# A change to a kernel

A Trainium2 kernel in Tile. Each change is traced through the code before it is run; then its result is given, and at the end why.

## The inputs

From the reference program:

~~~python
D_MODEL = 1024
BATCH = 1
SEQ = 2048
DEPTH = 1
DEC_BATCH = 8
DEC_SEQ = 16
PAST_LEN = 128
CHUNK = 64
GDN_HEADS = 4
GDN_HEAD_DIM = 128
GDN_WIDTH = GDN_HEADS * GDN_HEAD_DIM
SC_WIDTH = D_MODEL - GDN_WIDTH
GDN_CONV = 4
SC_CONV = 3
D_FF = -(-8 * D_MODEL // (3 * 256)) * 256
EPS = 1e-6
OFF_QKV = 3 * GDN_WIDTH
OFF_Z = OFF_QKV + GDN_WIDTH
OFF_B = OFF_Z + GDN_HEADS
OFF_A = OFF_B + GDN_HEADS
OFF_SB = OFF_A + SC_WIDTH
OFF_SC = OFF_SB + SC_WIDTH
IN_DIM = OFF_SC + SC_WIDTH
kernel_name = 'hybrid_gdn_shortconv_stream_step'
_drawn_inputs = setup_inputs
def setup_inputs(seed: int = 0) -> dict:
    key = jax.random.key(seed)
    ks = jax.random.split(key, 24)
    f32 = jnp.float32
    def nrm(k, shape, scale):
        return jax.random.normal(k, shape, f32) * scale
    def gain(k, shape):
        return 1.0 + 0.02 * jax.random.normal(k, shape, f32)
    dt = jnp.exp(jax.random.uniform(ks[9], (DEPTH, GDN_HEADS), f32, np.log(1e-3), np.log(1e-1)))
    return {
        'x_prompt': nrm(ks[0], (BATCH, SEQ, D_MODEL), 1.0),
        'x_sample': nrm(ks[1], (DEC_BATCH, DEC_SEQ, D_MODEL), 1.0),
        'cache_gdn_conv': nrm(ks[2], (DEPTH, DEC_BATCH, GDN_CONV - 1, 3 * GDN_WIDTH), 1.0),
        'state_gdn': nrm(ks[3], (DEPTH, DEC_BATCH, GDN_HEADS, GDN_HEAD_DIM, GDN_HEAD_DIM), 0.05),
        'cache_sc_conv': nrm(ks[4], (DEPTH, DEC_BATCH, SC_CONV - 1, SC_WIDTH), 1.0),
        'norm_mix_pre': gain(ks[5], (DEPTH, D_MODEL)),
        'w_in': nrm(ks[6], (DEPTH, D_MODEL, IN_DIM), D_MODEL ** -0.5),
        'conv_qkv_w': nrm(ks[7], (DEPTH, GDN_CONV, 3 * GDN_WIDTH), GDN_CONV ** -0.5),
        'a_log': jnp.log(jax.random.uniform(ks[8], (DEPTH, GDN_HEADS), f32, 1.0, 16.0)),
        'dt_bias': dt + jnp.log(-jnp.expm1(-dt)),
        'gdn_norm_w': gain(ks[10], (DEPTH, GDN_HEAD_DIM)),
        'conv_sc_w': nrm(ks[11], (DEPTH, SC_CONV, SC_WIDTH), SC_CONV ** -0.5),
        'w_o': nrm(ks[12], (DEPTH, D_MODEL, D_MODEL), D_MODEL ** -0.5),
        'norm_mix_post': gain(ks[13], (DEPTH, D_MODEL)),
        'norm_ffn_pre': gain(ks[14], (DEPTH, D_MODEL)),
        'w_gate': nrm(ks[15], (DEPTH, D_MODEL, D_FF), D_MODEL ** -0.5),
        'w_up': nrm(ks[16], (DEPTH, D_MODEL, D_FF), D_MODEL ** -0.5),
        'w_down': nrm(ks[17], (DEPTH, D_FF, D_MODEL), D_FF ** -0.5),
        'norm_ffn_post': gain(ks[18], (DEPTH, D_MODEL)),
    }
def setup_inputs(seed=0):
    import zlib
    import numpy as np
    out = dict(_drawn_inputs(seed))
    spreads = {}
    factors = {'gdn_norm_w': 5.744, 'norm_mix_post': 3.327, 'norm_ffn_pre': 3.429, 'norm_ffn_post': 5.037}
    for name, (base, spread) in spreads.items():
        noise = np.random.default_rng([zlib.crc32(name.encode()), seed]).standard_normal(out[name].shape)
        drawn = base * np.exp(spread * noise) if base else spread * noise
        out[name] = __import__('jax').numpy.asarray(drawn.astype(out[name].dtype))
    for name, factor in factors.items():
        out[name] = (out[name] * factor).astype(out[name].dtype)
    return out
~~~

## The kernel

This version passes the check below. Parts that the changes do not touch are left out, as marked.

~~~python
from contextlib import ExitStack
import numpy as np
import concourse.bass as bass
import concourse.tile as tile
from concourse import mybir
from concourse._compat import with_exitstack
F32 = mybir.dt.float32
F32R = mybir.dt.float32r
BF16 = mybir.dt.bfloat16
AF = mybir.ActivationFunctionType
ALU = mybir.AluOpType
PSUM = bass.MemoryType.PSUM
DRAM = bass.MemoryType.DRAM
P = 128
D = 1024
KD = D // P
# ... lines 17 to 19 left out
NT = 17
# ... lines 21 to 23 left out
EPS = 1e-6
NEG = -1.0e30
GROUPS = [[0, 1, 2, 3], [4, 5, 6, 7], [8, 9, 10], [11, 12, 16], [13, 14, 15]]
PLACE = {t: (gi, i) for gi, g in enumerate(GROUPS) for i, t in enumerate(g)}
MAXT = max(len(g) for g in GROUPS)
W1 = MAXT * P
WF = max(W1, 2 * P + NS * (LS + 3))
# ... lines 31 to 36 left out
PLAN = {0: (13, 19, 21, 25, 31, 34, 38, 51, (66, 68, 70), 75),
# ... lines 38 to 47 left out
NR, NKV, NACC = 3, 2, 3
# ... lines 49 to 59 left out
FCHUNKS = [range(0, 4), range(4, 8), range(8, 12), range(12, 16), range(16, 22)]
# ... lines 61 to 70 left out
    same = (i[:, None] // LS) == (i[None, :] // LS)
# ... lines 72 to 103 left out
):
    nc = tc.nc
    V, A, G, T = nc.vector, nc.scalar, nc.gpsimd, nc.tensor
    const = ctx.enter_context(tc.tile_pool(name="const", bufs=1))
# ... lines 108 to 126 left out
    neghalf = const.tile([P, 4 * MAXT], F32, name="neghalf")
    V.memset(neghalf, -0.5)
    def rstd(small, ss, n, scale, eps, tag):
        m = small.tile([P, n], F32, tag=tag[0] + "m", name=tag + "m")
        V.tensor_scalar(out=m, in0=ss, scalar1=scale, scalar2=eps, op0=ALU.mult, op1=ALU.add)
        r = small.tile([P, n], F32, tag=tag + "r", name=tag + "r")
        G.tensor_tensor(out=r, in0=m, in1=neghalf[:, :n], op=ALU.pow)
        return r
# ... lines 135 to 140 left out
    with ExitStack() as ph:
        psd = ps_p.enter_context(tc.tile_pool(name="psd", bufs=NPD, space=PSUM))
        pst = ps_p.enter_context(tc.tile_pool(name="pst", bufs=NPT, space=PSUM))
        gp = ph.enter_context(tc.tile_pool(name="gdn", bufs=1))
        wk = ph.enter_context(tc.tile_pool(name="wk", bufs=1))
        small = ph.enter_context(tc.tile_pool(name="small", bufs=2))
# ... lines 147 to 158 left out
        half = gp.tile([P, 4 * MAXT], F32, name="half")
# ... lines 160 to 169 left out
        cp = inner.enter_context(tc.tile_pool(name="cp", bufs=2))
# ... lines 171 to 206 left out
        def x_rows_load(tiles, i, nx):
            if not i:
                nx["ss"] = small.tile([P, 2 * MAXT], F32, tag="xss", name="xss")
                nx["hi"], nx["lo"], nx["xk"] = [], [], []
            nx["xt"] = []
            for q in range(2):
                xt = cp.tile([P, W1], F32, tag="x", name="xt")
# ... lines 214 to 216 left out
        def x_rows(i, nx):
            for q, xt in enumerate(nx["xt"]):
                acc = nx["ss"][:, q * MAXT + i:q * MAXT + i + 1]
                with tc.issue_after(mark["A"].ins):
                    A.activation(xt, xt, AF.Square, accum_out=acc)
        def x_factors(tiles, nx):
            n = len(tiles)
            ss = nx["ss"]
# ... lines 225 to 258 left out
                mark["rest"] = V.tensor_tensor(out=wl[:, c], in0=wr[:, c], in1=wh[:, c].bitcast(F32), op=ALU.subtract)
# ... lines 260 to 286 left out
        def flush(ins=None):
# ... lines 288 to 292 left out
        def conv_qkv(tiles, ci, ps, dst, rb):
# ... lines 294 to 297 left out
            acc = cp.tile([P, WF], F32, tag="acc", name="acc", bufs=NACC)
# ... lines 299 to 314 left out
            mark["V"] = taps(acc[:, :f], lambda d: R[:, d:d + f], w, 4)
            def silu():
                mark["A"] = A.activation(dst[:, :pc], acc[:, :pc], AF.Silu)
                if npr < n:
                    A.activation(sl(dst[:, pc:c]), segments(acc, pc, 0, 3 + LS)[:, :, 3:], AF.Silu)
            held_silu.append(silu)
            if rb is not None:
# ... lines 322 to 327 left out
        def sumsq(ps, n, ss, h):
            sq = cp.tile([P, W1], F32, tag="cs", name="sq")
            A.activation(sq[:, :n * P], ps[:, :n * P], AF.Square)
            V.tensor_reduce(out=ss[:, :4 * n].rearrange("p (t h) -> p h t", h=H)[:, h], in_=sq[:, :n * P].rearrange("p (t d) -> p t d", d=P),
                            axis=AX.X, op=ALU.add)
        def sm(nm, w=4 * MAXT):
            return small.tile([P, w], F32, tag=nm, name=nm)
        def finish_block(j, ps, g):
            tiles, n, rb = g["tiles"], g["n"], g["rb"]
# ... lines 337 to 339 left out
            if kind == "k":
                o = gp.tile([P, W1], F32, tag="kT", name="kT", bufs=H)
                conv_qkv(tiles, 4 + h, ps, o, rb)
                g["kT"].append(o)
# ... lines 344 to 348 left out
            if kind == "q":
                o = gp.tile([P, W1], F32, tag="qT", name="qT", bufs=H)
                conv_qkv(tiles, h, ps, o, rb)
                g["qT"].append(o)
# ... lines 353 to 356 left out
            if kind == "v":
                raw = cp.tile([P, W1], F32, tag="vraw", name="vraw", bufs=NKV)
                conv_qkv(tiles, 8 + h, ps, raw, rb)
                def later():
                    _, t3 = turned(raw, n)
                    for i in range(n):
                        A.activation(g["vt"][:, h, i], t3[:, i], AF.Copy, scale=g["rt"][:, 4 * i + h:4 * i + h + 1])
                return later
            if kind == "z":
                src = ps[:, :c]
                if rb is not None:
# ... lines 368 to 373 left out
            if kind == "C":
                g["cs"] = cs = cp.tile([P, W1], F32, tag="cs", name="cs")
                if rb is None:
# ... lines 377 to 379 left out
            if kind == "H":
                cs = g["cs"]
                g["acc"] = acc = cp.tile([P, WF], F32, tag="acc", name="acc", bufs=NACC)
                u = cp.tile([P, 3 + WF], F32, tag="R", name="u", bufs=NR)
                f = pc
                G.tensor_copy(u[:, 0:2], shist[:, h, :])
                V.tensor_mul(u[:, 2:2 + pc], cs[:, :pc], ps[:, :pc])
                G.tensor_copy(shist[:, h, :], u[:, pc:pc + 2])
# ... lines 388 to 393 left out
                mark["A"] = A.activation(acc[:, :f], u[:, 2:2 + f], AF.Copy, scale=w[:, 2:3])
                mark["V"] = taps(acc[:, :f], lambda d: u[:, d:d + f], w, 3)
            if kind == "B":
                acc = g["acc"]
                last = h == 3 and g["gi"] + 1 == len(GROUPS)
                yo = wk.tile([P, W1], F32, tag="ye", name="yo") if last else cp.tile([P, W1], F32, tag="cs", name="yo")
                V.tensor_mul(yo[:, :pc], acc[:, :pc], ps[:, :pc])
                if pc < c:
                    V.tensor_mul(v(yo), segments(acc, pc, 0, 2 + LS)[:, :, 2:], v(ps))
                if rb is not None:
                    V.tensor_mul(yo[:, :c], yo[:, :c], rb[:, :c])
                if last:
                    last_stores.append((mixs[g["gi"]][:, h, :], yo[:, :c]))
                else:
                    nc.scalar.dma_start(out=mixs[g["gi"]][:, h, :], in_=yo[:, :c])
        def gate_matmuls(hi, lo, n, ks=range(KD), ps=None):
            ps = ps or bank()
            for k in ks:
                for v in (hi, lo):
                    T.matmul(ps[:16, :n * P], wba[:, k, :], v[k][:, :n * P], start=(k == 0 and v is hi), stop=(k == KD - 1 and v is lo))
            return ps
        def gate_parts(nx, n):
# ... lines 416 to 422 left out
            A.activation(bsb[:, :c], ps[:, :c], AF.Identity, scale=gsct[:, 0:1], bias=gbia[:, 0:1])
            nx["bsb"] = bsb
        def gate_products(g, ps):
# ... lines 426 to 429 left out
            A.activation(bsb[:, :c], src, AF.Identity, scale=gsct[:16, 0:1], bias=gbia[:16, 0:1])
            g["bsb"] = bsb
        def gate_rates(g):
            n, bsb = g["n"], g["bsb"]
            ps = bank()
            w = 16 if g["rb"] is not None else P
# ... lines 436 to 445 left out
            else:
                V.tensor_reduce(out=y3, in_=ps[:, :P * n].rearrange("p (t q c) -> p t c q", q=4, c=32)[:, :, 0:8], axis=AX.X, op=ALU.add)
            V.tensor_scalar_max(mx[:, :m], yv[:, :m], 0.0)
            V.scalar_tensor_tensor(ab[:, :m], yv[:, :m], -1.0, yv[:, :m], op0=ALU.mult, op1=ALU.max)
            A.activation(e[:, :m], ab[:, :m], AF.Exp, scale=-1.0)
            V.tensor_scalar_add(u[:, :m], e[:, :m], 1.0)
            A.activation(l[:, :m], u[:, :m], AF.Ln)
            V.scalar_tensor_tensor(cr[:, :m], u[:, :m], -1.0, e[:, :m], op0=ALU.add, op1=ALU.subtract)
# ... lines 454 to 462 left out
        def gate_sums(g):
# ... lines 464 to 480 left out
            with tc.issue_after(A.activation(tl[:, :m], tl[:, :m], AF.Exp).ins):
# ... lines 482 to 487 left out
                A.activation(sb[:, :m].rearrange("p (t h) -> p t h", h=H), g["sp3"][:, :n, 0:4], AF.Exp, scale=-1.0)
# ... lines 489 to 502 left out
        def decay_mask(g, i):
            dt, nG, t = g["dt"], g["nG"], g["tiles"][i]
            with tc.issue_after(mark["V"].ins):
                for h in range(H):
                    V.scalar_tensor_tensor(dt[:, i, h, :], dt[:, i, h, :], nG[:, 4 * i + h:4 * i + h + 1],
                                           neg_s if t == SAMPLE else neg_p, op0=ALU.add, op1=ALU.add)
            if i + 1 == g["n"]:
                A.activation(dt[:, :i + 1], dt[:, :i + 1], AF.Exp)
        def decay_scale(g, i):
            dt = g["dt"][:, i]
            V.tensor_mul(dt, dt, bc(g["c2"][:, 4 * i:4 * i + 4]))
        def key_norms(g):
            m = 4 * g["n"]
            ssk, c2, rt = g["ssk"], sm("c2"), sm("rt")
            V.tensor_scalar_add(ssk[:, :m], ssk[:, :m], EPS)
            G.tensor_tensor(out=rt[:, :m], in0=ssk[:, :m], in1=half[:, :m], op=ALU.pow)
            V.reciprocal(c2[:, :m], ssk[:, :m])
            V.tensor_mul(c2[:, :m], c2[:, :m], g["beta"][:, :m])
            V.tensor_mul(g["tl"][:, :m], g["tl"][:, :m], c2[:, :m])
            g.update(c2=c2, rt=rt)
        def pair_keys(g, i):
            c = slice(i * P, (i + 1) * P)
# ... lines 525 to 528 left out
        def pair_queries(g, i):
            c = slice(i * P, (i + 1) * P)
# ... lines 531 to 534 left out
        def solve_load(g):
# ... lines 536 to 538 left out
            with tc.issue_after(wloads[-1].ins):
                nc.sync.dma_start(out=Ts, in_=half_eye)
            pk = wk.tile([P, H, P], F32, tag="kl", name="pk").rearrange("p h c -> p (h c)").rearrange("p (i x) -> p i x", i=32)
            if n < MAXT:
                G.memset(pk, 0.0)
            if g["npr"] < n:
                G.memset(U[:, g["npr"]], 0.0)
            for b in range(4):
                r = slice(32 * b, 32 * b + 32)
# ... lines 548 to 566 left out
        def level_a(g):
            n, npr, ud, td = g["n"], g["npr"], g["ud"], g["td"]
            ps = bank()
            for i in range(npr):
                for h in range(H):
                    q = (4 * i + h) * 32
                    for b in (0, 64):
                        r1, r2 = slice(b, b + 32), slice(b + 32, b + 64)
                        T.matmul(ps[r2, q:q + 32], AU[r1, i, h, r2], td[r1, i, h, :], start=True, stop=True)
# ... lines 576 to 578 left out
            with tc.issue_after(ins.ins):
                for b in range(2):
                    r = slice(32 * b, 32 * b + 32)
                    A.copy(AU[r, :npr, :, r], td[r, :npr])
                for b in range(4):
                    r = slice(32 * b, 32 * b + 32)
                    (V.tensor_copy if g["gi"] else A.copy)(U[r, :n, :, r], ud[r, :n])
            g["xs"] = xs
        def level_b(g):
            npr, ud, xs = g["npr"], g["ud"], g["xs"]
            ps = bank()
            for i in range(npr):
                for h in range(H):
                    q = (4 * i + h) * 32
                    for b in (0, 64):
                        r1, r2 = slice(b, b + 32), slice(b + 32, b + 64)
                        T.matmul(ps[r2, q:q + 32], ud[r2, i, h, :], xs[r2, i, h, 0:32], start=True, stop=True)
                        T.matmul(ps[r1, q:q + 32], xs[r2, i, h, 0:32], ud[r2, i, h, :], start=True, stop=True)
            p4 = lambda r: ps[r, 0:128 * npr].rearrange("p (t h c) -> p t h c", t=npr, h=H)
            for b in (0, 64):
                r1, r2 = slice(b, b + 32), slice(b + 32, b + 64)
                V.tensor_scalar_mul(U[r1, :npr, :, r2], p4(r1), -1.0)
                if b == 0:
                    V.tensor_scalar_mul(AU[r2, :npr, :, r1], p4(r2), -1.0)
            G.memset(AU[0:32, :npr, :, 32:64], 0.0)
        LO, HI = slice(0, 64), slice(64, 128)
# ... lines 605 to 630 left out
        def out_norm(g, i, o):
            sso = small.tile([P, H], F32, tag="sso", name="sso")
            for h in range(H):
                A.activation(junko, o[:, h, :], AF.Square, accum_out=sso[:, h:h + 1])
            e = small.tile([P, H], F32, tag="sqe", name="sqe")
            V.tensor_scalar(out=e, in0=g["ssq"][:, 4 * i:4 * i + 4], scalar1=EPS, scalar2=P * P * EPS, op0=ALU.add, op1=ALU.mult)
            V.tensor_add(e, e, sso)
            f = rstd(small, e, H, 1.0 / P, 0.0, "of")
            for h in range(H):
                A.activation(o[:, h], o[:, h], AF.Copy, scale=f[:, h:h + 1])
        def out_turn(g, i, o):
# ... lines 642 to 645 left out
            V.scalar_tensor_tensor(ot, h4(ps), g_hd, g["sz"][:, :, i * P:(i + 1) * P], op0=ALU.mult, op1=ALU.mult)
            if i + 1 < g["npr"] or g["gi"] + 1 < len(GROUPS):
                nc.scalar.dma_start(out=mixo[g["tiles"][i]], in_=ot)
            else:
                last_stores.append((mixo[g["tiles"][i]], ot))
        def tail_keys(g, i):
            kl = wk.tile([P, H, P], F32, tag="kl", name="kl")
            for h in range(H):
                A.activation(kl[:, h], g["kt"][:, h, i], AF.Copy, scale=g["tl"][:, 4 * i + h:4 * i + h + 1])
            return kl
        def chunk(g, i):
            c = slice(i * P, (i + 1) * P)
# ... lines 658 to 662 left out
            for h in range(H):
                q = 4 * i + h
                V.scalar_tensor_tensor(r[:, h], ps[:, h * P:(h + 1) * P], g["neG"][:, q:q + 1], g["vt"][:, h, i],
                                       op0=ALU.mult, op1=ALU.add)
# ... lines 667 to 670 left out
            for h in range(H):
                A.activation(o[:, h], ps[:, h * P:(h + 1) * P], AF.Copy, scale=g["eG"][:, 4 * i + h:4 * i + h + 1])
# ... lines 673 to 684 left out
            for h in range(H):
                V.scalar_tensor_tensor(Sn[:, h, :], S[:, h, :], g["eL"][:, 4 * i + h:4 * i + h + 1],
                                       ps[:, h * P:(h + 1) * P], op0=ALU.mult, op1=ALU.add)
# ... lines 688 to 697 left out
        def sample_start(g, i):
            kz, qz = (wk.tile([P, 1024], F32, tag=tg, name=nm)[:, :32 * NS] for tg, nm in (("As", "kz"), ("Ts", "qz")))
            pair = small.tile([P, 2], F32, tag="pair", name="pair", bufs=1)
            with tc.issue_after(mark["V"].ins):
                V.tensor_reduce(out=pair, in_=smask.rearrange("p (j e) -> p e j", e=2), axis=AX.X, op=ALU.add)
            G.memset(kz, 0.0)
            G.memset(qz, 0.0)
            kl = AU[:, MAXT - 1]
            G.tensor_tensor(out=kl, in0=g["kt"][:, :, i, :], in1=bc(g["tl"][:, 4 * i:4 * i + 4]), op=ALU.mult)
            smp.update(kz=kz, qz=qz, kl=kl, neG=g["neG"][:, 4 * i:4 * i + 4], r=g["vt"][:, :, MAXT - 1], yt=[q[:, W1 - P:] for q in g["qT"]],
                       o=g["sz"][:, :, W1 - P:], ye=g["dt"][:, MAXT - 1, 0:2], pair=pair)
        def sample_head(g, i, h):
            c = slice(i * P, (i + 1) * P)
# ... lines 711 to 714 left out
            for z, src in ((kz, g["kT"][h]), (qz, g["qT"][h])):
                z2, s2 = (a.rearrange("p (j x) -> p j x", j=NS // 2) for a in (z, src[:, c]))
                for e in range(2):
                    G.tensor_copy(z2[:, :, 48 * e:48 * e + LS], s2[:, :, LS * e:LS * e + LS])
# ... lines 719 to 725 left out
            V.scalar_tensor_tensor(r[:, h, :], ps[:, :P], smp["neG"][:, h:h + 1], g["vt"][:, h, i, :],
                                   op0=ALU.mult, op1=ALU.add)
# ... lines 728 to 740 left out
            for j, ps in enumerate(pss):
                r_ = slice(32 * j, 32 * j + 32)
                T.matmul(ps[:, :2 * P], kl[r_, h, :], ye[r_].rearrange("p s v -> p (s v)"), start=True, stop=True)
            for s in range(NS):
                V.scalar_tensor_tensor(st[:, s], st[:, s], g["eLs"][:, NS * h + s:NS * h + s + 1],
                                       pss[s // 2][:, s % 2 * P:s % 2 * P + P], op0=ALU.mult, op1=ALU.add)
# ... lines 747 to 756 left out
        def plan(g, nx, events):
            gi, n, npr = g["gi"], g["n"], g["npr"]
            def at(t, f, *a):
                events.setdefault(t, []).append(lambda: f(*a))
# ... lines 761 to 763 left out
            rates, sums, decay, mask, norms, pairs, load, store, levels, chunks = PLAN[gi]
# ... lines 765 to 768 left out
            for i in range(n):
                at(mask + i, decay_mask, g, i)
                at(pairs + 3 * (i // 2) + i % 2 - 1, decay_scale, g, i)
                at(pairs + 3 * (i // 2), pair_keys, g, i)
# ... lines 773 to 793 left out
            if nx is not None:
# ... lines 795 to 827 left out
        region = ph.enter_context(ExitStack())
        region.enter_context(tc.manual_schedule(engines={mybir.EngineType.PE}))
        tiles = GROUPS[0]
# ... lines 831 to 835 left out
        G.memset(idle.bitcast(F32), 0.0)
# ... lines 837 to 839 left out
        for k in range(KD):
            raw = (U if k < 4 else AU)[:, k % 4].rearrange("p h c -> p (h c)")[:, :c]
            nc.sync.dma_start(out=raw, in_=xs0[k])
            raws.append(raw)
# ... lines 844 to 847 left out
        wba_after = mark["rest"]
        for k, raw in enumerate(raws):
            if k % 2:
                sq = cp.tile([P, W1], F32, tag="cs" if k < 4 else "vraw", name="sq", bufs=2 if k < 4 else NKV)
            else:
                sq = xbuf()
                sqs.append(sq)
            with tc.issue_after(mark["cast"].ins), tc.issue_after(mark["rest"].ins):
                if k in (1, 3):
                    V.tensor_mul(sq[:, :c], raw, raw)
                else:
                    A.activation(sq[:, :c], raw, AF.Square)
# ... lines 860 to 879 left out
        G.memset(hist, 0.0)
        G.memset(shist, 0.0)
# ... lines 882 to 884 left out
        G.memset(wbag, 0.0)
        with tc.issue_after(mark["hi"].ins):
            A.copy(wba[:, :, 0:8], wba_r)
            A.activation(nega, vec[:, 141:145], AF.Exp)
        with tc.issue_after(wba_after.ins):
# ... lines 890 to 898 left out
        rx = rstd(small, psn[:, :2 * n].rearrange("p (t c) -> p t c", c=2)[:, :, 0], n, 1.0 / D, EPS, "x")
# ... lines 900 to 904 left out
        G.memset(U, 0.0)
        def constants():
            with tc.issue_after(wloads[-1].ins):
                nc.sync.dma_start(out=masks, in_=consts[:, 256:904])
        events = {9: [constants]}
        def caches():
            with tc.issue_after(wloads[-1].ins):
                nc.sync.dma_start(out=cch, in_=cache_c)
                nc.sync.dma_start(out=sch, in_=cache_s)
        for gi, tiles in enumerate(GROUPS):
            if gi == 1:
                events.setdefault(30, []).append(caches)
# ... lines 917 to 943 left out
            if nx is not None:
# ... lines 945 to 961 left out
        gpost = op.tile([P, D], F32, name="gpost")
        ojunk = op.tile([P, 512], BF16, name="ojunk")
        spare = [op.tile([P, D], F32, tag="hx", name="hx"), op.tile([P, KD, P], F32, tag="ht", name="ht"),
                 oa.tile([P, KD, P], F32, tag="mr", name="mr")]
        wo = {k: [oa.tile([P, D], F32R, name=f"{nm}{k}") for nm in ("woh", "wol")] for k in reversed(range(KD))}
# ... lines 967 to 974 left out
        for k in range(KD):
# ... lines 976 to 981 left out
            else:
                wr = op.tile([P, D], F32, tag="xo", name="wor", bufs=2)
# ... lines 984 to 986 left out
            if k < 2:
                ready_m.append(mix_split(early_m[k]))
# ... lines 989 to 991 left out
        def o_load(t):
# ... lines 993 to 999 left out
            xt = op.tile([P, D], F32, tag="xo", name="xo", bufs=2)
            nc.sync.dma_start(out=xt, in_=x[t])
            return mr, xt
        rows_in, omark = {0: o_load(0)}, {}
        def o_tile(t):
            mr, xt = rows_in.pop(t)
# ... lines 1006 to 1017 left out
            ss = op.tile([P, 4], F32, tag="oss", name="oss", bufs=2)
            for n in range(2):
                A.activation(ojunk, pss[n], AF.Square, accum_out=ss[:, n:n + 1])
            V.tensor_add(ss[:, 0:1], ss[:, 0:1], ss[:, 1:2])
            r = rstd(op, ss[:, 0:1], 1, 1.0 / D, EPS, "ox")
            for n in range(2):
                c = slice(n * 512, (n + 1) * 512)
                V.scalar_tensor_tensor(pss[n], pss[n], r, gpost[:, c], op0=ALU.mult, op1=ALU.mult)
                omark["V"] = V.tensor_add(xt[:, c], xt[:, c], pss[n])
            nc.scalar.dma_start(out=x2d[t], in_=xt)
            if t + 1 < NT:
                o_rows(t, xt, ss)
            else:
                omark["last"] = lambda: o_rows(t, xt, ss)
        def o_rows(t, xt, ss):
            for n in range(2):
                omark["A"] = A.activation(ojunk, xt[:, n * 512:(n + 1) * 512], AF.Square, accum_out=ss[:, 2 + n:3 + n])
            V.tensor_add(ss[:, 2:3], ss[:, 2:3], ss[:, 3:4])
            r = rstd(op, ss[:, 2:3], 1, 1.0 / D, EPS, "oy")
            hx = op.tile([P, D], F32, tag="hx", name="hx") if t else spare[0]
            V.tensor_scalar_mul(hx, xt, r)
# ... lines 1039 to 1057 left out
    SUMS = ("sA", "sB", "sC", "sD")
    SUMF = range(12, 20, 2)
    def down_chunk(ch):
        c = len(FCHUNKS[ch]) // 2
        def load(q):
            r = []
            for f in (FCHUNKS[ch][2 * q], FCHUNKS[ch][2 * q + 1]):
                t = dr.tile([P, D], F32, tag="dr", name="dr", bufs=4)
                with tc.issue_after(wl[0].ins) if not dring else ExitStack():
# ... lines 1067 to 1069 left out
        def part(i, q):
# ... lines 1071 to 1073 left out
            elif i == 2:
                V.tensor_sub(b12, b22, b12)
            elif i == 3:
                V.tensor_sub(b11, b22, b11)
            elif i == 5:
# ... lines 1079 to 1084 left out
            else:
                pool, b = (dr, NDR) if m < NDR else (da, NDQ) if m < NDR + 2 + NDQ else (dn, NDW - NDR - 2 - NDQ)
                w = pool.tile([P, 2, 512], F32R, tag="dw", name="dw", bufs=b)
                w = [w[:, 0], w[:, 1]]
            with tc.issue_after(cast[0].ins) if cast else ExitStack():
                A.copy(w[0], v)
            e = V if n % 3 == 2 else G
# ... lines 1092 to 1110 left out
    dorder = range(len(FCHUNKS))
    late = ctx.enter_context(ExitStack())
    KH = KD // 2
    PARTS = ("B11", "T3", "T1", "T2", "B21", "T4", "B22")
    HW = max(len(g) for g in FGROUPS) * P // 2
    with ExitStack() as ph:
        ks = ctx.enter_context(tc.tile_pool(name="ks", bufs=1, reuse_waits="tile"))
# ... lines 1118 to 1127 left out
        def ffn_sums(gi, hs, fs, sums=None, ks=range(KH)):
            hw = len(FGROUPS[gi]) * P // 2
            t3, t2 = sums or ([], [])
            for k in ks:
                b11, b12, b21, b22 = blocks(gi, hs, k)
                t3.append(fs.tile([P, HW], F32, tag="t3", name="ft3", bufs=KH)[:, :hw])
                V.tensor_sub(t3[k], b22, b12)
                V.tensor_sub(b12, b12, b11)
                t2.append(fs.tile([P, HW], F32, tag="t2", name="ft2", bufs=KH)[:, :hw])
                V.tensor_sub(t2[k], b22, b12)
            return t3, t2
        def ffn_prep(gi, hs, sums=None, fs=None):
# ... lines 1140 to 1142 left out
            for nm in PARTS:
                for k in range(KH):
                    b11, b12, b21, b22 = blocks(gi, hs, k)
                    if nm == "T3" and not sums:
                        t3.append(ks.tile([P, 512], F32R, tag=SUMS[k], name="ft3").bitcast(F32)[:, :hw])
                        V.tensor_sub(t3[k], b22, b12)
                    elif nm == "T1" and not sums:
                        V.tensor_sub(b12, b12, b11)
                    elif nm == "T2" and not sums:
                        V.tensor_sub(b12, b22, b12)
                    elif nm == "T4":
# ... lines 1154 to 1159 left out
                    X[nm][0].append(h)
                    X[nm][1].append(l)
                yield X
        with tc.tile_pool(name="fs", bufs=1, reuse_waits="tile") as fs:
# ... lines 1164 to 1168 left out
            for i in range(len(PARTS)):
                with tc.issue_after(omark["A"].ins), tc.issue_after(omark["V"].ins):
# ... lines 1171 to 1179 left out
        def gu_weights(gi, f):
            pool = fb if (gi * NF + f) % 2 else fe
            rg = pool.tile([P, D], F32, tag="rg", name="rg")
            ru = pool.tile([P, D], F32, tag="ru", name="ru")
            a11, a12, a21, a22 = rg[:, :512], rg[:, 512:], ru[:, :512], ru[:, 512:]
            e0 = V if gi else G
# ... lines 1186 to 1188 left out
            elif gi:
# ... lines 1190 to 1200 left out
            for i, (v, e) in enumerate(((a11, e0), (s[2], V), (s[0], G), (s[1], V), (a12, e0), (a22, e0), (s[3], V))):
                w = wpair()
                if v is None:
# ... lines 1204 to 1212 left out
        def ffetch(n=7):
            if n == 7 and not forder:
                return
            if not fpend or len(fpend[-1][2]) == 7:
                gi, f = forder.pop(0)
                fpend.append((gi, f, [], gu_weights(gi, f)))
            for _ in range(n):
                fpend[-1][2].append(next(fpend[-1][3]))
        def product(ps, w, b, first):
# ... lines 1222 to 1224 left out
            for k in range(KH):
                c = slice(k * P, (k + 1) * P)
                for ci, (w_, b_) in enumerate(((wh, bh), (wh, bl), (wl, bh))):
                    T.matmul(ps, w_[:, c], b_[k][:, :hw], start=(first and k == 0 and ci == 0),
                             stop=(k == KH - 1 and ci == 2), skip_group_check=not first)
# ... lines 1230 to 1243 left out
        side = ExitStack()
        ffetch(7 - NWE)
        def gate_up(gi, f, X, banks):
# ... lines 1247 to 1252 left out
            b1, b3, b4, b2 = banks
            s1, s7, s5 = ct("m1"), ct("m7"), ct("m5")
            A.copy(s1, b1)
            A.copy(s7, b3)
            ins = A.copy(s5, b4)
            with tc.issue_after(ins.ins):
                while fstores:
                    nc.scalar.dma_start(**fstores.pop(0))
            product(b1, w["A12"], X["B21"], False)
# ... lines 1262 to 1265 left out
            V.tensor_add(u2, s1, b2)
            (V if gi else G).tensor_tensor(out=s7, in0=s7, in1=s5, op=ALU.add)
            sg0 = ct("m5")
            A.activation(sg0, b1, AF.Silu)
            c21, c12 = ct("c21"), ct("c12")
            V.tensor_add(c21, u2, b3)
            (V if gi else G).tensor_tensor(out=s7, in0=s7, in1=u2, op=ALU.add)
# ... lines 1273 to 1275 left out
            q, c = kk // 2, len(FCHUNKS[ch]) // 2
# ... lines 1277 to 1286 left out
            gmark["V"] = V.tensor_mul(v2, s7, c12)
            if n % 2:
                for vi, v in enumerate((v1, v2)):
                    fstores.append(dict(out=lastd[ch][:, kk % 2, q, vi * 64:vi * 64 + 64], in_=v[:, hw - 64:hw]))
            if kk % 2:
# ... lines 1292 to 1296 left out
                for j in range(n // 2):
                    fstores.append(dict(out=partd[gi][ch][j, :, 1:7, q, :], in_=pt[:, :, j * P:(j + 1) * P]))
            else:
                fstores.append(dict(out=partd[gi][ch][:, :, 0, q, :].rearrange("j p c -> p j c"),
# ... lines 1301 to 1304 left out
        held, first_parts, gmark, fstores = {}, [], {}, []
        for gi in range(len(FGROUPS)):
            if gi:
                *_, hid = ffn_prep(gi, hs, t3)
            for f in range(NF):
                gate_up(gi, f, hid, gu_start(gi, f, hid))
                if (gi, f) == (0, 0):
                    omark["last"]()
# ... lines 1313 to 1316 left out
                if gi + 1 < len(FGROUPS):
                    if 4 <= f < 4 + KD:
                        with tc.issue_after(wl[0].ins):
                            hs.append(next(hload))
                    if f in SUMF:
                        with tc.issue_after(gmark["V"].ins):
                            t3 = ffn_sums(gi + 1, hs, fd, t3 if f > SUMF[0] else None, [SUMF.index(f)])
                elif f == 2:
                    side.close()
                    dr = late.enter_context(tc.tile_pool(name="dr", bufs=1, reuse_waits="tile", side="right"))
                    c = len(FCHUNKS[0]) // 2
                    a = dr.tile([P, 2, c * P], F32, tag="ar0", name="ar0")
                    with tc.issue_after(wl[0].ins):
                        nc.sync.dma_start(out=a, in_=partd[0][0][0, :, 0:2].rearrange("p i q c -> p i (q c)"))
                    first_parts = [dr.tile([P, 2, c * P], F32R, name=f"as0{i}") for i in range(3)]
                elif f == 4:
                    with tc.issue_after(gmark["A"].ins), tc.issue_after(gmark["V"].ins):
# ... lines 1334 to 1336 left out
                    a = dr.tile([P, 2, c * P], F32, tag="ar0", name="ar0")
                    with tc.issue_after(wl[0].ins):
# ... lines 1339 to 1341 left out
                elif f == 7:
                    with tc.issue_after(gmark["A"].ins), tc.issue_after(gmark["V"].ins):
# ... lines 1344 to 1347 left out
                elif 10 <= f < 12 + NDR:
                    with tc.issue_after(gmark["A"].ins), tc.issue_after(gmark["V"].ins):
                        prep_step(1)
    with ExitStack() as ph:
        da = ph.enter_context(tc.tile_pool(name="da", bufs=1, reuse_waits="tile"))
        dn = ph.enter_context(tc.tile_pool(name="dn", bufs=1, reuse_waits="tile"))
        MC = max(len(c) for c in FCHUNKS)
        def acc_add(dst, ps, eng=V):
            return eng.tensor_tensor(out=dst, in0=dst, in1=ps, op=ALU.add)
        def rows(u):
            gi, j = u
            g, hw = FGROUPS[gi][0] * P, len(FGROUPS[gi]) * P // 2
            n = P if j < len(FGROUPS[gi]) // 2 else 64
            return [(g + j * P, n), (g + hw + j * P, n)]
        yr = y.rearrange("t p d -> (t p) d")
        def load_x2(xt, p0, r0, n):
            while n:
                t, o = divmod(r0, P)
                m = min(n, P - o)
                nc.sync.dma_start(out=xt[p0:p0 + m], in_=x2d[t][o:o + m])
                p0, r0, n = p0 + m, r0 + m, n - m
        def split(v, e, first=False):
            n = v.shape[-1]
            a = da.tile([P, 2, MC * P // 2], F32R, tag="as", name="as", bufs=NDA)
            ins = A.copy(a[:, 0, :n], v)
            if first:
                cast[:] = [ins]
            e.tensor_tensor(out=a[:, 1, :n], in0=v, in1=a[:, 0, :n].bitcast(F32), op=ALU.subtract)
            return a
        def load_parts(src, lo, hi, front=False):
            n = src.shape[-2] * P
            a = da.tile([P, 4 * MC * P // 2], F32, tag="ar", name="ar", bufs=3)
            a = a[:, :(hi - lo) * n].rearrange("p (i c) -> p i c", c=n)
            (nc.gpsimd if front else nc.sync).dma_start(out=a, in_=src[:, lo:hi].rearrange("p i q c -> p i (q c)"))
            return [a[:, i] for i in range(hi - lo)]
        def product(ps, ch, a, i, start):
            c = len(FCHUNKS[ch]) // 2
            while (ch, i, c - 1) not in dring:
                prep_step(1)
            for q in range(c):
                w = dring[ch, i, q]
# ... lines 1389 to 1427 stand in the diff
            gi, j = u
            c = len(FCHUNKS[ch]) // 2
            end = ch == len(FCHUNKS) - 1
            src = partd[gi][ch][j]
            duo = pairs.index(u) < 2
            ready = first_parts[:2] if (ch, u) == (0, pairs[0]) else first_parts[2:] if (ch, u) == (0, pairs[1]) else []
            if duo:
                parts = ready + load_parts(src, len(ready), 7 if len(ready) == 2 else 4, not ch)
                yield
            else:
                parts = load_parts(src, 0, 2) + load_parts(src, 2, 4)
            if u == pairs[1] and not ch or u != pairs[1] and ch or not duo:
                parts += load_parts(src, 4, 7)
            if u not in acc:
                acc[u] = dn.tile([P, 4, 512], F32, name=f"acc{gi}_{j}")
            a1, a3, a2, a4 = (acc[u][:, i] for i in range(4))
            b1, b2, b3, b4 = (fbank() for _ in range(4))
            for i, (b, mid, dst) in enumerate(((b1, True, a4), (b2, True, a4), (b3, True, a4), (b4, True, a4),
                                               (b1, False, a1), (b2, False, a2), (b3, False, a3))):
                if i == 3 and len(parts) == 4:
# ... lines 1448 to 1467 stand in the diff
            a1, a2 = load_parts(src, 0, 2)
            if u not in acc:
                acc[u] = [dn.tile([P, 512], F32, name=f"accs{h}") for h in range(2)]
            c1, c2 = acc[u]
            b1, b2 = fbank(), fbank()
            a1, a2 = split(a1, V), split(a2, V)
            product(b1, ch, a1, 0, True)
            product(b2, ch, a1, 1, True)
# ... lines 1476 to 1492 stand in the diff
                gpo = dn.tile([P, D], F32, name="gpo")
                nc.sync.dma_start(out=gpo, in_=rows_[1].partition_broadcast(P))
                junk = dn.tile([P, 512], BF16, name="junkd")
            spare = 0 if end else NDW - 7 * (len(chunk) // 2) + 2
            duo = [down_pair(ch, u, False) for u in pairs[:2]]
            for i in (0, 1, 0, 0, 1, 1) + (0, 1) * 5 if not ch else (0, 1) * 8:
                next(duo[i])
            for d in duo:
                next(d, None)
            cast.clear()
# ... lines 1503 to 1514 stand in the diff
    a["x"] = np.concatenate([f["x_prompt"].reshape(16, P, D), f["x_sample"].reshape(1, P, D)])
    xt = a["x"].reshape(NT * P, D).T.reshape(KD, P, NT * P)
    a["xT"] = np.concatenate([xt[:, :, t * P:(t + 1) * P] for g in GROUPS for t in g], axis=2)
    a["xs0"] = a["xT"][:, :, :len(GROUPS[0]) * P]
    w = f["w_in"][0]
    off = {"q": 0, "k": 512, "v": 1024, "z": 1536, "B": 2056, "C": 2568, "H": 3080}
    order = [("k", h) for h in range(4)] + [("v", h) for h in range(4)] + [("q", h) for h in range(4)]
    order += [("z", h) for h in range(4)]
    for b in range(4):
        order += [("C", b), ("H", b), ("B", b)]
    a["w_in"] = np.stack([w[:, off[c] + P * b:off[c] + P * (b + 1)].reshape(KD, P, P).transpose(1, 0, 2) for c, b in order])
    w_ba = w[:, 2048:2056].reshape(KD, P, 8).transpose(1, 0, 2)
    a["w_o"] = f["w_o"][0].reshape(KD, P, D)
    gu = np.stack([f["w_gate"][0], f["w_up"][0]])
    a["w_gu"] = gu.reshape(2, KD, P, NF, P).transpose(3, 0, 2, 1, 4)
    a["w_dn"] = f["w_down"][0].reshape(NF, P, D)
    conv_w = f["conv_qkv_w"][0].reshape(4, 12, P).transpose(2, 1, 0)
    sc_w = f["conv_sc_w"][0].reshape(3, 4, P).transpose(2, 1, 0)
    gates = np.zeros((P, 6), np.float32)
    gates[:, 0:4] = f["a_log"].reshape(1, 4)
    gates[:, 4] = ([-1.0] * 4 + [1.0] * 4) * 16
    gates[4:8, 5] = f["dt_bias"].reshape(4)
    a["cache_c"] = f["cache_gdn_conv"][0].reshape(NS, 3, 12, P).transpose(3, 2, 0, 1)
    a["cache_s"] = f["cache_sc_conv"][0].reshape(NS, 2, 4, P).transpose(3, 2, 0, 1)
    a["state"] = f["state_gdn"][0]
    a["vecs"] = np.concatenate([f["norm_mix_pre"][0].reshape(KD, P).T, f["norm_ffn_pre"][0].reshape(KD, P).T,
                                f["gdn_norm_w"][0].reshape(1, P).T, conv_w.reshape(P, 48), sc_w.reshape(P, 12),
                                w_ba.reshape(P, 64), gates], axis=1)
    a["rows"] = np.concatenate([f["norm_mix_post"], f["norm_ffn_post"]])
    a["consts"] = shape_constants()
    return {k: np.ascontiguousarray(v) for k, v in a.items()}
_OUTS = [("y", (NT, P, D)), ("conv_p", (P, 12, 3)), ("sc_p", (P, 4, 2)), ("state_p", (P, H, P)),
         ("conv_s", (P, 12, NS, 3)), ("sc_s", (P, 4, NS, 2)), ("state_s", (NS, H, P, P))]
def kernel(**inputs):
# ... lines 1549 to 1552 left out
    for name, a in pack(inputs).items():
        arrays[f"in_{name}"] = a
        args.append(nc.dram_tensor(f"in_{name}", a.shape, mybir.dt.from_np(a.dtype), kind="ExternalInput").ap())
    for name, shape in _OUTS:
        args.append(nc.dram_tensor(f"out_{name}", shape, F32, kind="ExternalOutput").ap())
# ... lines 1558 to 1561 left out
    return (
        o["y"][:16].reshape(1, 2048, D),
        o["y"][16].reshape(8, 16, D),
# ... lines 1565 to 1571 left out
~~~

## The check

Each version is built for the chip and then run in the instruction-level simulator with its race detector on. The run must end, and the outputs must be finite and agree with the reference within bounds. A version can fail by a data race, a semaphore race, a deadlock, NaN or inf, wrong values, a read of memory that it has not written, or a refusal by the build. The simulator fills memory that was never written with NaN and refuses most reads of bytes that still belong to an earlier tile. Tile gives a tile its slot at its first write; tiles of one tag take their slots in the order in which the code first writes them, while other ready work may be reordered; a deadlock over slots is found when the kernel is built. The race detector takes semaphore waits and drains, with what follows from them, as order. Queue order serves between TensorE's matmuls and transposes, except in the row-tile case below; on another engine it does not order a compute instruction's write after an earlier compute instruction's read, whatever the distance. It also counts as data races, when nothing orders them, two engines on one PSUM bank and 32-partition quadrant, reads included; two matmuls from different row tiles of one tiling mode into one bank and quadrant; and two Pool instructions in which different Q7 cores both read or both write the same 16 partitions, the cores being counted from each operand's start partition. A wait on an engine's compute instruction covers its earlier compute instructions. Most reads of SBUF or PSUM bytes last written under another tensor's name are refused, padding included.

## Change 1, to the kernel above

~~~diff
--- before.py
+++ after.py
@@ -1389,39 +1389,33 @@
                 for ci, (x_, y_) in enumerate(((0, 0), (0, 1), (1, 0))):
                     T.matmul(ps, a[:, x_, q * P:(q + 1) * P], w[y_], start=(start and q == 0 and ci == 0),
                              stop=(q == c - 1 and ci == 2), skip_group_check=True)
-        def finish(v, places, tail=False, hold=False):
-            m = dr.tile([P, D], F32, tag="dr", name="xm", bufs=4).rearrange("p (h c) -> p h c", h=2) if tail else None
-            m = [m[:, h] for h in range(2)] if tail else v
+        def finish(v, places, first=0, apart=False):
+            m = dr.tile([P, D], F32, tag="dr", name="xm", bufs=4).rearrange("p (h c) -> p h c", h=2) if apart else None
+            m = [m[:, h] for h in range(2)] if apart else v
             xt = dr.tile([P, D], F32, tag="dr", name="xr", bufs=4)
             for p0, (r0, n) in places:
                 load_x2(xt, p0, r0, n)
             ss = dn.tile([P, 2], F32, tag="ss2", name="fss2", bufs=2)
-            for h in range(2):
-                A.activation(junk, v[h], AF.Square, accum_out=ss[:, h:h + 1])
-                if tail:
-                    ins = V.tensor_mul(m[h], v[h], gpo[:, 512 * h:512 * h + 512])
-            V.tensor_add(ss[:, 0:1], ss[:, 0:1], ss[:, 1:2])
-            r = rstd(dn, ss[:, 0:1], 1, 1.0 / D, EPS, "f3" if tail else "f4" if held_rows else "f2")
-            if not tail:
-                for h in range(2):
-                    ins = V.tensor_mul(v[h], v[h], gpo[:, 512 * h:512 * h + 512])
-            def rest(h, ins=None):
-                c = slice(512 * h, 512 * h + 512)
-                with tc.issue_after(ins.ins) if ins else ExitStack():
-                    ins = V.scalar_tensor_tensor(xt[:, c], m[h], r, xt[:, c], op0=ALU.mult, op1=ALU.add)
-                for p0, (r0, n) in places:
-                    (nc.scalar if (tail or hold) and not h else nc.sync).dma_start(out=yr[r0:r0 + n, c], in_=xt[p0:p0 + n, c])
-                return ins
-            if hold:
-                held_rows.append(rest)
-                return
-            if tail:
-                ins = held_rows[0](0, ins)
-            for h in range(2):
-                ins = rest(h, ins if tail else None)
-            if tail:
-                for q, h in ((0, 1), (1, 0), (1, 1)):
-                    ins = held_rows[q](h, ins)
+            r = dn.tile([P, 1], F32, tag="fr", name="fr", bufs=2)
+            def half(h):
+                A.activation(junk, v[h], AF.Square, scale=D ** -0.5, accum_out=ss[:, h:h + 1])
+                if h == first:
+                    V.tensor_scalar_add(ss[:, h:h + 1], ss[:, h:h + 1], EPS)
+                V.tensor_mul(m[h], v[h], gpo[:, 512 * h:512 * h + 512])
+            def rest():
+                V.tensor_add(ss[:, 0:1], ss[:, 0:1], ss[:, 1:2])
+                G.tensor_tensor(out=r, in0=ss[:, 0:1], in1=neghalf[:, 0:1], op=ALU.pow)
+                for h in (first, 1 - first):
+                    c = slice(512 * h, 512 * h + 512)
+                    V.scalar_tensor_tensor(xt[:, c], m[h], r, xt[:, c], op0=ALU.mult, op1=ALU.add)
+                    for p0, (r0, n) in places:
+                        (nc.scalar if apart and h == first else nc.sync).dma_start(out=yr[r0:r0 + n, c], in_=xt[p0:p0 + n, c])
+            return half, rest
+        def finish_all(v, places):
+            half, rest = finish(v, places)
+            half(0)
+            half(1)
+            rest()
         def evac(dst, ps, ch):
             return A.copy(dst, ps) if ch == 0 else acc_add(dst, ps)
         def down_pair(ch, u, last):
@@ -1448,20 +1442,31 @@
                     parts += load_parts(src, 4, 7)
                 e = V if i in ((0,) if end else (0, 3)) or (duo and not ch and len(ready) < 2) else G
                 product(b, ch, ready[i] if i < len(ready) else split(parts[i], e, duo and not ch), i, mid)
-                if dst is a4 and i:
+                if end and i > 4:
+                    V.tensor_sub(dst, dst, b)
+                elif dst is a4 and i:
                     acc_add(a4, b)
                 else:
                     evac(dst, b, ch)
+                if end and i == 3:
+                    V.tensor_sub(a2, a4, a2)
+                    V.tensor_sub(a3, a4, a3)
+                    r1, r2 = rows(u)
+                    if last:
+                        half2, rest2 = finish((a2, a4), [(0, r2)], 1)
+                        half2(1)
+                        half1, rest1 = finish((a1, a3), [(0, r1)], 0, True)
+                if last and end and i > 3:
+                    (half1, half2, half1)[i - 4](int(i == 6))
+                    if i > 4:
+                        (rest2, rest1)[i - 5]()
                 if last:
                     prep_step(c)
                 if duo:
                     yield
-            if end:
-                V.tensor_sub(a2, a4, a2)
-                V.tensor_sub(a3, a4, a3)
-                r1, r2 = rows(u)
-                finish((a1, a3), [(0, r1)], hold=last)
-                finish((a2, a4), [(0, r2)], hold=last)
+            if end and not last:
+                finish_all((a1, a3), [(0, r1)])
+                finish_all((a2, a4), [(0, r2)])
             yield
         def down_single(ch, u):
             src = lastd[ch]
@@ -1476,17 +1481,14 @@
             evac(c2, b1, ch)
             product(b1, ch, a2, 4, False)
             product(b2, ch, a2, 6, False)
-            end = ch == len(FCHUNKS) - 1
-            with tc.high_priority() if end else ExitStack():
-                ins = evac(c1, b1, ch)
-                with tc.issue_after(ins.ins) if end else ExitStack():
-                    acc_add(c2, b2)
-            if end:
+            evac(c1, b1, ch)
+            acc_add(c2, b2)
+            if ch == len(FCHUNKS) - 1:
                 r1, r2 = rows(u)
-                finish(acc[u], [(0, r1), (64, r2)], True)
+                finish_all(acc[u], [(0, r1), (64, r2)])
         pairs = [(gi, j) for gi, g in enumerate(FGROUPS) for j in range(len(g) // 2)]
         single = (len(FGROUPS) - 1, len(FGROUPS[-1]) // 2)
-        acc, held_rows = {}, []
+        acc = {}
         for ch, chunk in enumerate(FCHUNKS):
             end = ch == len(FCHUNKS) - 1
             if ch == 2:
@@ -1503,12 +1505,12 @@
             if not end:
                 down_single(ch, single)
             for k, u in enumerate(pairs[2:], 2):
+                if end and k == len(pairs) - 1:
+                    down_single(ch, single)
                 for _ in down_pair(ch, u, k == len(pairs) - 1):
                     pass
                 if k <= 6:
                     prep_step(spare * (k - 1) // 5 - spare * (k - 2) // 5)
-            if end:
-                down_single(ch, single)
 def pack(i):
     f = {k: np.asarray(v) for k, v in i.items()}
     a = {}
~~~

### Trace

**Step 1. Inventory.**
- Hunk 1 rewrites `finish`: it now takes `first` and `apart`, uses tags "dr" (`xm`, `xr`, bufs=4), "ss2" (bufs=2) and a new "fr" (bufs=2) in `dn`, and returns the closures `half` and `rest`. `finish_all` calls them in order. The `rstd` call, `held_rows` and the `issue_after` edges go.
- Hunk 2, `down_pair`: in the end chunk, `a2` and `a3` are turned into differences after i=3, and products 5 and 6 are subtracted. The last pair's epilogue is spread over i=3 to 6. The old block after the loop serves the other pairs through `finish_all`.
- Hunk 3, `down_single`: the priority context goes and `finish_all` is called; `held_rows` is dropped from `acc, held_rows`.
- Hunk 4: in the end chunk the single unit runs before the last pair.

**Step 2. Is the algebra kept?** Old: `a4` gains b1, b2, b3, b4 at i=0..3; then a1 += b1, a2 += b2, a3 += b3; at the end a2 = a4 - a2 and a3 = a4 - a3. New, at i=3: `acc_add(a4, b)` comes first in code, because `end and i > 4` is false and `dst is a4 and i` is true. Then `V.tensor_sub(a2, a4, a2)` and the same for a3. At i=5 `V.tensor_sub(dst, dst, b)` has dst=a2 and b=b2, giving a4 - a2 - b2, equal to the old a4 - (a2 + b2). At i=6 the same holds for a3 and b3. At i=4 dst is a1, `i > 4` is false, and `evac` adds b1 as before. The test `dst is a4` compares the very object in the tuple. The signs hold.

**Step 3. Is a4 altered before a2 and a3 have taken it?** `half2(1)` runs `V.tensor_mul(m[h], v[h], gpo...)` with m = v = (a2, a4), so it overwrites a4. In code it follows both subtractions inside the same i=3 block. Later i=5 and i=6 use only a2, a3 and the banks. So the in-place product is after the last reader of the raw a4, apart from the ACT Square, which is traced before the multiply and ordered by Tile's dependency tracking.

**Step 4. Does each half see final data?** `(half1, half2, half1)[i - 4](int(i == 6))`: i=4 gives half1(0), which is a1, after its `evac`. i=5 gives half2(0), which is a2, after the subtraction of b2; then `(rest2, rest1)[0]` is rest2, both halves of (a2, a4) done. i=6 gives half1(1), which is a3, after b3; then rest1. All four halves are processed once, and neither `rest` precedes its second half. The names `half1`, `half2` are bound at i=3, before use at i=4, under the same condition `last and end`.

**Step 5. The norm.** Old: r = (sum / D + EPS)^-0.5. New: ACT computes func(scale * in), as the Trainium skill's ScalarE page on activation LUTs gives it, so Square with scale 1024**-0.5 = 0.03125 accumulates in^2/1024. EPS is added when `h == first`: for finish_all that is h=0, once; for half2, first=1, at h=1, once; for half1, first=0, at h=0, once. `rest` adds the two columns and Pool raises to -0.5 with `neghalf[:, 0:1]`. `neghalf` lives in `const`, was set by `V.memset(neghalf, -0.5)` and is read with [P,1], as `rstd` did. The multiplication by gpo comes before r in both versions. Values agree up to rounding.

**Step 6. ss columns unwritten?** In half2 column 1 is written first, with column 0 only at i=5. The in-between instruction reads column 1 alone. The sum in `rest` follows both. The accumulator output needs no preset: the older `finish` wrote `accum_out` into a fresh `ss` likewise, and each column takes exactly one activation. No NaN enters there.

**Step 7. Slots of "dr".** First writes near the end, in code order: xr, xr for the pair before the single (A1, A2), xr for the single (S), then for the last pair xr2 by `load_x2` at i=3, xr1 by `load_x2` in the second `finish`, and xm by V in half1(0) at i=4. Although `m` is requested before `xt`, its slot comes at first write. The live set at i=4 is xr2, xr1, xm and perhaps S: four. xr2 can wait for an older tile, xr1 for A1, xm for A2; all those readers are stores and V work traced earlier, none depending on the last pair's late steps. No ring closes. The weight loads sharing this tag for chunk 4 precede, since `product` insists on dring entries in earlier pairs.

**Step 8. Slots of "ss2" and "fr".** Order of ss: A2, S, ss2 (half2 at i=3), ss1 (half1 at i=4). ss1 needs S freed, which ends with S's V add and Pool pow, traced before the last pair. fr: first writes S, fr2 at i=5, fr1 at i=6; fr1 needs the last read of the S tile, in the single's `rest`, or of fr2, in `rest2`. Two slots suffice. Space shrinks: the "fm" and f2r, f3r, f4r tiles go, two small fr slots come.

**Step 9. The moved single.** `down_single(ch, single)` needs weights 0, 1, 4, 6 of chunk 4; `product` asks `(ch, i, c - 1) not in dring`, and all seven were used by the duo before. Its `acc[u]` was made in chunk 0, because other chunks call it when `not end`. It takes two banks from `fbank()`, then the last pair takes four; in chunks 0 to 3 the same single-then-pair sequence follows the duo. The fbank definition is left out. `evac(c1, b1, ch)` and `acc_add(c2, b2)` keep their order in the code; dropping the priority and the `issue_after` edge alters timing only. The local `end` removed from it is not read further.

**Step 10. Duo and generator shape.** For pairs 0 and 1 in chunk 4 the number of yields is unchanged: eight nexts per generator, then `next(d, None)` runs `finish_all` twice. `r1, r2` were set at i=3 in the same generator frame.

**Step 11. Legality.** `V.tensor_sub(dst, dst, b)` has one PSUM input, which the Trainium skill's PSUM page allows for VectorE; Pool touches only ss, neghalf and r in SBUF. All compute operands start at partition 0, so neither the two-quadrant hazard nor a Pool core overlap arises. Bank access by V against the PE's next product into b1 or b2 is inside one tensor per bank and is serialized by Tile. `half` inside `finish` is local and does not rebind the outer tile used in `key_norms`.

**Step 12. Stores.** `rest` stores both column halves for every place: `yr[r0:r0 + n, c]`. For the last pair r1 and r2 are distinct 128-row spans; for the single two 64-row spans. All of y is covered once. `held_rows` appears in no printed remaining line.

**Step 13. Weighing.** No step left a fault. The riskiest new access is the early in-place scaling of a4 by `half2(1)`, closed by `V.tensor_sub(a3, a4, a3)` standing before it with no later raw reader. The residual risk lies in slot waits on "dr" and in the unseen prep code. The forecast is a pass.

Verdict before the run: it passes the check (chance of passing: 88 in 100).

### Result

The version passed the check.

## Why change 1 passed

A near version deadlocked:

~~~text
DeadlockException: Deadlock detected!
Tile xr_24122 (needed by I-24123, InstDMACopy from kernel.py::1367) is waiting for a slot of tag 'dr' of pool 'dr' (bufs=4); all of that tag's slots are held by xr_23903, xr_23910, xr_23931, xr_23938.
Tile fss2_23912 (needed by I-23955, InstActivation from kernel.py::1401) is waiting for a slot of tag 'ss2' of pool 'dn' (bufs=2); all of that tag's slots are held by fss2_23905, fss2_23933.
If the tiles on a line above must be live at the same time, raise bufs= for their tag or give some of them another tag.
  line 1554, in kernel: with tile.TileContext(nc, schedule_with_timeline_sim=TLS) as tc:
~~~

From that version to this one:

~~~diff
--- before.py
+++ after.py
@@ -1412,4 +1412,9 @@
                         (nc.scalar if apart and h == first else nc.sync).dma_start(out=yr[r0:r0 + n, c], in_=xt[p0:p0 + n, c])
             return half, rest
+        def finish_all(v, places):
+            half, rest = finish(v, places)
+            half(0)
+            half(1)
+            rest()
         def evac(dst, ps, ch):
             return A.copy(dst, ps) if ch == 0 else acc_add(dst, ps)
@@ -1448,9 +1453,10 @@
                     V.tensor_sub(a3, a4, a3)
                     r1, r2 = rows(u)
-                    half2, rest2 = finish((a2, a4), [(0, r2)], 1)
-                    half2(1)
-                    half1, rest1 = finish((a1, a3), [(0, r1)], 0, last)
-                if end and i > 3:
-                    (half1, half2, half1)[i - 4](i == 6)
+                    if last:
+                        half2, rest2 = finish((a2, a4), [(0, r2)], 1)
+                        half2(1)
+                        half1, rest1 = finish((a1, a3), [(0, r1)], 0, True)
+                if last and end and i > 3:
+                    (half1, half2, half1)[i - 4](int(i == 6))
                     if i > 4:
                         (rest2, rest1)[i - 5]()
@@ -1459,4 +1465,7 @@
                 if duo:
                     yield
+            if end and not last:
+                finish_all((a1, a3), [(0, r1)])
+                finish_all((a2, a4), [(0, r2)])
             yield
         def down_single(ch, u):
@@ -1477,8 +1486,5 @@
             if ch == len(FCHUNKS) - 1:
                 r1, r2 = rows(u)
-                half, rest = finish(acc[u], [(0, r1), (64, r2)])
-                half(0)
-                half(1)
-                rest()
+                finish_all(acc[u], [(0, r1), (64, r2)])
         pairs = [(gi, j) for gi, g in enumerate(FGROUPS) for j in range(len(g) // 2)]
         single = (len(FGROUPS) - 1, len(FGROUPS[-1]) // 2)
~~~

It holds because the duo's epilogues are never half open together. In the end chunk `for i in ... (0, 1) * 8: next(duo[i])` alternates the two generators. The passing version puts the spread epilogue under `if last:`, and the duo runs `finish_all` after its loop, completing each `finish` before the next.

The near version ran `half2(1)` at i=3 for every pair. Both duo generators reached i=3 before the first reached i=4, so `fss2_23905` and `fss2_23933` took both "ss2" slots. `fss2_23912`, created in the first generator for `half1`, was then left waiting for a slot at I-23955, the Square of `half1(0)`. `fss2_23905` is released only after `half2(0)` and `rest2` at i=5. Likely `half2(0)` could not overtake, since both Squares write the one `junk` tile in code order; the message does not name that link. The four xr tiles of the two duo pairs stayed held for the unreached `rest` calls, so `xr_24122`, likely the next pair's load, waited too.

For the last pair alone, two ss tiles and two xr plus `xm` fit, because all earlier finishes are complete in code order. The message gives the held slots, here bufs=2; that the last uses of their tiles lie behind the waiting write is read from the code.

On a chip. No chip run of this version is shown, and a pass in the simulator leaves that open.

The trace in hindsight. The forecast was right. Steps 7 and 8 decided it: they order the first writes of "dr" and "ss2" for the pair before the single, the single and the last pair, and those counts stand. They start "near the end", so the two interleaved duo generators were never counted against bufs=2; step 10 checked only yields and noted that `finish_all` runs after them, without drawing the slot consequence. Step 13 named the scaling of a4 as the riskiest access, and slot waits only on "dr".

Step 3 is false in "Later i=5 and i=6 use only a2, a3 and the banks": `rest2` at i=5 also reads a4, scaled, as `m[1]`; no raw read follows. Step 9's banks rest on the omitted `fbank`, and step 11's "one tensor per bank" is a guess. The pass settles the "dr" and prep-code doubts for the checker.

To carry over. When an epilogue is spread over steps of a generator, list every caller that interleaves two generators, and count the tiles of each tag opened before either can finish, in code order, against bufs.
